# A change to a kernel

A Trainium2 kernel in raw Bass. Each change is traced through the code before it is run; then its result is given, and at the end why.

## The inputs

From the reference program:

~~~python
D_MODEL = 2048
BATCH = 1
SEQ = 512
DEPTH = 1
DEC_BATCH = 8
DEC_SEQ = 8
PAST_LEN = 2048
PAGE_SIZE = 128
ATT_WIDTH = D_MODEL // 2
SSM_WIDTH = D_MODEL - ATT_WIDTH
HEAD_DIM = 128
N_ATT_HEADS = ATT_WIDTH // HEAD_DIM
SSM_GROUP = 16
N_SSM_GROUPS = SSM_WIDTH // SSM_GROUP
SSM_STATE = 64
D_FF = 4 * D_MODEL
Q_BLOCK = 128
ALPHA = (2 * DEPTH) ** 0.25
BETA = (8 * DEPTH) ** -0.25
LN_EPS = 1e-5
N_MOD = 6
IN_COLS = 3 * ATT_WIDTH + N_ATT_HEADS + SSM_WIDTH
SCALE = HEAD_DIM ** -0.5
FORGET_BIAS_LO = 2.0
FORGET_BIAS_HI = 10.0
kernel_name = "fox_s5_parallel_heads_deepnorm_adaln_step"
~~~

The reference program's inputs, by name, type and shape:

~~~text
x_prompt: float32 [1, 512, 2048]
x_sample: float32 [8, 8, 2048]
c_prompt: float32 [1, 2048]
c_sample: float32 [8, 2048]
cache_k: float32 [1, 160, 128, 8, 128]
cache_v: float32 [1, 160, 128, 8, 128]
cache_logf: float32 [1, 160, 128, 8]
state_ssm_re: float32 [1, 8, 64, 64]
state_ssm_im: float32 [1, 8, 64, 64]
page_table: int32 [8, 16]
w_ada: float32 [1, 2048, 12288]
b_ada: float32 [1, 12288]
w_in: float32 [1, 2048, 4104]
b_f: float32 [1, 8]
w_o: float32 [1, 2048, 2048]
a_re: float32 [1, 64, 64]
a_im: float32 [1, 64, 64]
log_dt: float32 [1, 64]
b_re: float32 [1, 64, 64, 16]
b_im: float32 [1, 64, 64, 16]
c_re: float32 [1, 64, 16, 64]
c_im: float32 [1, 64, 16, 64]
d_skip: float32 [1, 64, 16]
w_glu: float32 [1, 64, 16, 32]
b_glu: float32 [1, 64, 32]
ln1_g: float32 [1, 2048]
ln1_b: float32 [1, 2048]
w_up: float32 [1, 2048, 8192]
w_down: float32 [1, 8192, 2048]
ln2_g: float32 [1, 2048]
ln2_b: float32 [1, 2048]
~~~

## The kernel

This version passes the check below. Parts that the changes do not touch are left out, as marked.

~~~python
import math
from contextlib import ExitStack
import concourse.bass as bass
from concourse import mybir
ALU = mybir.AluOpType
ACT = mybir.ActivationFunctionType
AX = mybir.AxisListType
F32 = mybir.dt.float32
F32R = mybir.dt.float32r
I32 = mybir.dt.int32
P = 128
D = 2048
KC = D // P
SEQ = 512
NB = 8
NQ = 8
NS = NB * NQ
NT = SEQ // P
TILES = NT + 1
# ... lines 20 to 25 left out
G = 64
GC = 16
NST = 64
T = 8
NCH = SEQ // T
NJ = NCH + NB
GP = G // 2
# ... lines 33 to 47 left out
GK = 2
CW = 512
# ... lines 50 to 61 left out
def program(nc, a, o):
    with ExitStack() as ctx:
        base = 16512
        end = 229368
        def at(name, shape, off, dt=F32):
            n = 4
            for s in shape[1:]:
                n *= s
# ... lines 70 to 77 stand in the diff
                  "s_done": ("p_s", 32), "n_acc": ("p_acc", 8), "n_ev": ("p_n", 32), "mx": ("lf_w", 1),
                  "d_const": ("hsel", 1), "totl": ("lf_e", 1), "offs": ("f_acc", 1), "D": ("lg", 1),
                  "D_out": ("v_out", 64), "exp": ("p_T", 32), "pt_t": ("p_t", 32), "pt_ev": ("kout", 8),
                  "o_n": ("kturn", 8), "o_T": ("tokT", 3), "o_ev": ("lfT", 1), "z2": ("lfo", 1),
# ... lines 82 to 91 stand in the diff
            return REUSED[name][1] if name in REUSED else 0
        def S(name):
            if name in REUSED:
                name = REUSED[name][0]
            if name not in sems:
                sems[name] = ctx.enter_context(nc.semaphore(name))
            return sems[name]
# ... lines 99 to 106 left out
        W0 = 20224
# ... lines 108 to 138 left out
        R0 = X0 + 73728
# ... lines 140 to 191 left out
        def split_act(e, g, gl, first, hid):
# ... lines 193 to 195 left out
            nc.scalar.activation(whi[gl % NW][:, :, :], rawt(g)[:, :, :], ACT.Copy).then_inc(S("w_hi"), 1)
        def split_dve(e, g, gl):
            e.wait_ge(S("w_hi"), g + 1)
            nc.vector.tensor_tensor(wlo[gl % NW][:, :, :], rawt(g)[:, :, :],
                                    whi[gl % NW][:, :, :].bitcast(F32), ALU.subtract).then_inc(S("w_lo"), 1)
# ... lines 201 to 204 left out
        def pe_chunk(e, c, g0, gl0, kinds, nk, hi, lo, sm, free, after=None, need=None, close=True, end=None,
                     tiles=range(TILES), where=bank):
# ... lines 207 to 237 left out
        def norm_dve(e, own, name, src, t, wait, rnd=0, dst=None, st=None):
# ... lines 239 to 261 left out
        def norm2_act(e, t, rnd):
            r = tile_rows(t)
            v = (rstd[0:r, 0:1], soft[0:r, 6:7])[rnd - 1]
            e.wait_ge(S("a_var"), TILES + 2 * t + rnd)
# ... lines 266 to 269 left out
        def turn_pe(e, name, src, t, rnd=0, only=None):
            e.wait_ge(S(name + "_xn"), TILES * rnd + t + 1)
# ... lines 272 to 286 left out
        def turn_keep(e, t):
            for i, (tt, q) in enumerate(GROUPS):
# ... lines 289 to 296 left out
                nc.scalar.activation(dst, src, ACT.Copy).then_inc(S("a_val"), 1)
        def modulate(e, own, j):
# ... lines 299 to 309 left out
            sh = modT[:, ks, 1:1 + NB].unsqueeze(3).to_broadcast(shape)
            own(nc.vector.tensor_tensor(v, v, sc, ALU.mult))
            nc.vector.tensor_tensor(v, v, sh, ALU.add).then_inc(S("m_val"), 1)
            for k in (4 * j + 1, 4 * j + 3):
                e.wait_ge(S("m_hi"), k + j + 1)
                nc.vector.tensor_tensor(xlo[:, k, :], xv[:, k, :], xhi[:, k, :].bitcast(F32),
                                        ALU.subtract).then_inc(S("m_low"), 1)
            e.wait_ge(S("m_hi"), 5 * j + 5)
            nc.vector.tensor_tensor(xsm[:, ks, NS:2 * NS], xsv[:, ks, :], xsm[:, ks, 0:NS].bitcast(F32),
                                    ALU.subtract).then_inc(S("m_low"), 1)
        def modulate_high(e, j):
            for k in range(4 * j, 4 * j + 4):
                e.wait_ge(S("m_val"), k + j + 1)
                nc.scalar.activation(xhi[:, k, :], xv[:, k, :], ACT.Copy).then_inc(S("m_hi"), 1)
            e.wait_ge(S("m_val"), 5 * j + 5)
            ks = slice(4 * j, 4 * j + 4)
            nc.scalar.activation(xsm[:, ks, 0:NS], xsv[:, ks, :], ACT.Copy).then_inc(S("m_hi"), 1)
        def modulate_low(e, k):
            e.wait_ge(S("m_hi"), k + k // 4 + 1)
            nc.gpsimd.tensor_tensor(xlo[:, k, :], xv[:, k, :], xhi[:, k, :].bitcast(F32),
                                    ALU.subtract).then_inc(S("m_lo"), 1)
        def turn_rows(e, own, name, shift):
            for i, (t, q) in enumerate(GROUPS):
# ... lines 333 to 340 left out
                sh = modT[:, shift * KC + 8 * q:shift * KC + 8 * q + 8, 1:1 + NB]
# ... lines 342 to 364 left out
        def turn_act(e, name, i):
            e.wait_ge(S(name + "_val"), NGR + i + 1)
            nc.scalar.activation(turn_dst(i, 0), turn_src(i), ACT.Copy).then_inc(S(name + "_hi"), 1)
        def turn_pool(e, name, i):
            e.wait_ge(S(name + "_hi"), i + 1)
            nc.gpsimd.tensor_tensor(turn_dst(i, 1), turn_src(i), turn_dst(i, 0).bitcast(F32),
                                    ALU.subtract).then_inc(S(name + "_lo"), 1)
# ... lines 372 to 376 left out
        ADB0 = [16 * len(range(3 + i, ADA1 * KC // GK, 6)) for i in range(3)]
# ... lines 378 to 444 left out
        def ada_slot(e, x):
# ... lines 446 to 450 left out
            for q in (2 * ph, 2 * ph + 1) if x < NGP else ():
                g = (n - ADA1) * NGC + q
                e.wait_ge(S(f"adb_full{g % 3}"), ADB0[g % 3] + 16 * (g // 3) + 16)
# ... lines 454 to 475 left out
        def p_sp(e):
            e.wait_ge(S("w_used"), NGT)
            e.wait_ge(S("fcum"), 1)
            for r in (0, 32):
                e.dma_start(nraw[r:r + H, :], nfc[:, 0:SEQ]).then_inc(S("bf_in"), 16)
# ... lines 481 to 511 left out
        def p_pool(e):
# ... lines 513 to 517 left out
            for k in range(8):
                e.dma_start(u_d[k * P:k * P + P, :, NCH:NJ], usb[:, k, :, :]).then_inc(S("usb_out"), 16)
# ... lines 520 to 523 left out
            for t in range(NT):
                e.wait_ge(S("kout"), 2 * t + 2)
                e.dma_start(o["k_prompt"][0, 0, t * P:t * P + P].rearrange("s h d -> s (h d)"),
                            kout[t][:, :]).then_inc(S(f"k_out{t % 2}"), 16)
# ... lines 528 to 533 left out
            sh = [P, GP, GC]
# ... lines 535 to 544 left out
            e.wait_ge(S("cc"), 2)
            for i in range(2):
                done = ("Y_re", "Y_im")[i]
                for k in range(2):
                    gs = slice(GH * k, GH * k + GH)
                    sh = [P, GH, T, GC]
# ... lines 551 to 556 left out
                    nc.gpsimd.tensor_tensor(y, y, ytmp[:, :, :, :], (ALU.add, ALU.subtract)[i]).then_inc(S(done), 1)
                    e.wait_ge(S(done), k + 1)
        def p_pe(e):
# ... lines 560 to 596 left out
            def values(h):
                e.wait_ge(S("p_T"), 4 * h + 4)
                if h >= 1:
                    e.wait_ge(S("cc"), 2)
# ... lines 601 to 635 left out
            for h in range(H):
# ... lines 637 to 639 left out
                if h == 1:
                    e.wait_ge(S("c_raw"), 256)
# ... lines 642 to 647 left out
        def p_dve(e):
# ... lines 649 to 656 left out
            e.wait_ge(S("bf_in"), 48)
# ... lines 658 to 660 left out
            nc.vector.tensor_tensor(nhl[lo, :], nraw[lo, :], nhl[lo, :].bitcast(F32), ALU.subtract).then_inc(
# ... lines 662 to 705 left out
        def p_act(e):
            def keys(n):
                t, hh = n // 2, n % 2
                e.wait_ge(S("kturn"), n + 1)
                nc.scalar.activation(kout[t][:, hh * 512:hh * 512 + 512], ps[6 + n % 2][:, :], ACT.Copy).then_inc(
# ... lines 711 to 728 left out
            def turned(h, tiles):
                for i in tiles:
                    n = 4 * h + i
                    e.wait_ge(S("p_t"), n + 1)
                    nc.scalar.activation(pT[h % 2][:, 0:i + 1, i * P:i * P + P],
                                         ps[4 + i % 2][:, 0:(i + 1) * P].rearrange("p (k n) -> p k n", n=P),
                                         ACT.Copy).then_inc(S("p_T"), 1)
            exps(0, range(NT))
            shares(0)
            for h in range(H):
# ... lines 739 to 749 left out
                if h == 1:
                    for i in range(2):
# ... lines 752 to 754 left out
                        nc.scalar.activation(cc[:, i], cT, ACT.Copy, scale=(1.0, -1.0)[i]).then_inc(S("cc"), 1)
                if h == H - 1:
                    e.wait_ge(S("powers"), 1)
                    nc.scalar.activation(ps[3][:, :], PR[:, :, :, :].rearrange("p i g t -> p (i g t)"), ACT.Copy).then_inc(
                        S("prp"), 1)
                e.wait_ge(S("p_acc"), h + 1)
                nc.scalar.activation(qT[:, h, :], ps[6 + h % 2][:, :], ACT.Copy).then_inc(S("p_o"), 1)
        kpad_d = scratch("kpad_d", (G, GC, 15 * GC))
        zs_d = scratch("zs_d", (AW, T, NJ))
        GH = GP // 2
        NX = GP // 2
        Y = [at(f"Y{i}", [P, GP, T + 1, GC], W0 + 18432 * i) for i in range(2)]
# ... lines 767 to 773 stand in the diff
        Hd = at("Hd", [P, 2, GP, NJ], W0 + 92160)
        craw = at("craw", [P, 2, 4, P], W0 + 36864)
        Kst = at("Kst", [32, GP, T * GC], W0 + 92160)
        Kbd = at("Kbd", [P, 2, GP, 32], W0 + 75776)
        zt = at("zt", [P, 8, 112], W0 + 83968)
        U = at("U", [P, G, NJ], W0 + 55296)
# ... lines 780 to 783 left out
        wbd = at("wbd", [P, 8, 2, P], W0 + 110592)
        zg = at("zg", [P, 8, T * NJ], W0 + 55296)
        Hst = at("Hst", [P, NCH + 1, 2, GP], R0 + 16384)
        bb = at("bb", [P, 2, GP, GC], W0 + 111104)
        bt = at("bt", [P, 2, GP, GC], W0 + 40960)
        cc = at("cc", [P, 2, GP, GC], W0 + 115200)
        Mb = [at(f"Mb{i}", [P, 8, P], R0 + 33280 + 4096 * i) for i in range(3)]
        P9 = at("P9", [P, T + 1, 2, GP], R0 + 49664)
        PR = at("PR", [P, 2, GP, T], R0 + 56064)
        hs = at("hs", [P, 2, NB, GP], R0 + 47616)
        prm = at("prm", [P, 16, GP], R0 + 51968)
        rt = at("rt", [P, 2, 2, GP], R0 + 54016)
        prmr = at("prmr", [GP, 2, P], R0 + 54528)
        h0 = at("h0", [P, 2, NB, GP], R0 + 45568)
        bgi = at("bgi", [8, 2, 8, GC], R0 + 58112)
        bgT = at("bgT", [P, 2, 8], R0 + 59392)
        d32 = at("d32", [32, GP], R0 + 59776)
        d32i = at("d32i", [GP, 32], R0 + 59904)
        ldi = at("ldi", [1, G], R0 + 60032)
# ... lines 803 to 808 stand in the diff
        XP = 8
        GLN = T * NJ // 2
# ... lines 811 to 817 stand in the diff
        GR = GK0 + 14
        assert GR + 4 == NGC * (ADA - ADA1)
        def adw_buf(g):
            return adw[g % 3] if g < GR else adx[g - GR]
# ... lines 822 to 825 left out
        K_TURN = {3: ADA2 + 1, 7: ADA2 + 2}
        K_MOD = {4: ADA2 + 1}
        def adw_load(e, g):
# ... lines 829 to 835 stand in the diff
                e.wait_ge(S("ada_g"), p - 1)
            if g < GR:
                e.wait_ge(S(f"adb_full{g % 3}"), ADB0[g % 3] + 16 * (g // 3) + 16)
            for k2 in range(GK):
                k = q * GK + k2
# ... lines 841 to 853 left out
        def adw_part(e, p):
            e.wait_ge(S("ada_used"), NGC * (p + 1))
            nc.scalar.activation(gparw[p % 2][:, :], ps[4 + p % 2][:, :], ACT.Copy).then_inc(S("ada_g"), 1)
# ... lines 857 to 872 left out
        def s_sp(e):
            p_done(e)
            for g in range(GW, GW + 3):
                adw_load(e, g)
            for i, n in enumerate(["state_ssm_re", "state_ssm_im"]):
                for k in range(2):
                    e.dma_start(h0r[:, i, k, :], a[n][0, 4 * k:4 * k + 4].rearrange(
                        "b (gp r) n -> (b gp) (r n)", r=2)).then_inc(S("prm_in"), 16)
            for g in range(GW + 3, GW + 8):
                adw_load(e, g)
# ... lines 883 to 897 stand in the diff
                for t in range(T):
                    e.dma_start(zs_d[256 * q:256 * q + 256].rearrange("(g e) t j -> t e g j", e=GC)[t],
                                Z[t * GC:t * GC + GC, 16 * q:16 * q + 16, :]).then_inc(S("z_out"), 16)
            def z_load(q):
                e.wait_ge(S("z_out"), 128 * q + 128)
                e.wait_ge(S("y_acc"), 4 * q + 4)
                e.dma_start(zg[:, 2 * q:2 * q + 2, :], zs_d[256 * q:256 * q + 256].rearrange(
                    "(k f) t j -> f k (t j)", f=P)).then_inc(S("zg_in"), 16)
            for b in range(8):
# ... lines 907 to 910 left out
                for s in range(T):
                    w = (T - 1 - s) * GC
                    e.dma_start(Mb[b % 3][s * GC:s * GC + GC, :, :],
# ... lines 914 to 920 stand in the diff
                                        a["w_glu"][0][:, :, i * GC:(i + 1) * GC].rearrange(
                                            "(k r) c e -> r c k e", r=8)[r]).then_inc(S("wbd"), 16)
                if b == 4:
# ... lines 924 to 929 left out
            for i, n in enumerate(["ssm_re", "ssm_im"]):
# ... lines 931 to 933 left out
                e.dma_start(o[n + "_prompt"][0, 0].rearrange("(gp r) n -> gp (r n)", r=2),
                            hout[0:GP, i, 2, :]).then_inc(S("st_out"), 16)
# ... lines 936 to 943 left out
            e.wait_ge(S("zg_in"), 64)
            e.wait_ge(S("st_out"), 96)
        def s_pe(e):
            p_done(e)
            def turn(b):
                e.wait_ge(S("X_re"), b + 1)
                e.wait_ge(S("X_im"), b + 1)
# ... lines 951 to 957 left out
            def inputs(b):
# ... lines 959 to 970 left out
                mm.then_inc(S("s_acc"), 1)
# ... lines 972 to 985 left out
            e.wait_ge(S("Kbd"), 1)
            e.wait_ge(S("s_prm"), 1)
            e.wait_ge(S("Y_re"), 2)
            e.wait_ge(S("Y_im"), 2)
            for b in range(8):
                if b >= 2:
                    e.wait_ge(S("K_ev"), b - 1)
                for q in range(4):
                    gp = 4 * b + q
                    acc = ps[6 + b % 2]
                    nc.tensor.matmul(acc[0:32, q * P:q * P + P], Kbd[:, 0, gp, :], Y[0][:, gp, 0:T, :], start=True,
                                     stop=False)
                    nc.tensor.matmul(acc[0:32, q * P:q * P + GC], dd[:, gp, :], eye16[:, :], start=False, stop=False,
                                     skip_group_check=True)
                    mm = nc.tensor.matmul(acc[0:32, q * P:q * P + P], Kbd[:, 1, gp, :], Y[1][:, gp, 0:T, :],
                                          start=False, stop=True)
                mm.then_inc(S("K_acc"), 1)
                if b < 7:
                    adw_pe(e, GK0 + 2 * b)
# ... lines 1005 to 1012 stand in the diff
            e.wait_ge(S("ada_g"), ADA - 1)
            e.wait_ge(S("ada_m"), ADA - 1)
            def states():
                e.wait_ge(S("hs"), 1)
                for i in range(2):
                    for k in range(2):
                        nc.tensor.transpose(ps[0][:, (2 * i + k) * P:(2 * i + k + 1) * P],
# ... lines 1020 to 1026 stand in the diff
                if b >= 2:
                    e.wait_ge(S("gelu"), 2 * b - 2)
                for q in range(4):
                    gp = 4 * b + q
                    acc = [ps[2 + 2 * (b % 2) + r][:, q * NJ:q * NJ + NJ] for r in range(2)]
# ... lines 1032 to 1034 left out
                    for i in range(2):
                        for r in range(2):
                            rp = slice(r * 64, r * 64 + 64)
                            mm = nc.tensor.matmul(acc[r], Y[i][rp, gp, 1:T + 1, :], Hd[rp, i, gp, :], start=False,
# ... lines 1039 to 1041 left out
            def gates(q):
                e.wait_ge(S("zg_in"), 16 * q + 16)
                if q == 0:
                    e.wait_ge(S("ada_m"), ADA)
                    e.wait_ge(S("wbd"), 256)
# ... lines 1047 to 1068 left out
        def s_pool(e):
            own = owns["pool"]
            p_done(e)
            e.dma_start(pageid[:, :], a["page_table"].rearrange("b (k o) -> (b k) o", o=1)).then_inc(S("pageid"), 16)
            e.dma_start(pages[:, :], a["page_table"].rearrange("(o b) k -> o (b k)", o=1)).then_inc(S("pages_in"), 16)
            nc.gpsimd.memset(zt[:, :, :], 0.0).then_inc(S("zt"), 1)
# ... lines 1075 to 1086 stand in the diff
            e.wait_ge(S("D_out"), B("D_out") + 16)
            e.wait_ge(S("y_acc"), 16)
            bias(e, 0)
        def x_part(e, own, b):
            gs = slice(2 * b, 2 * b + 2)
            sh = [P, 2, T, GC]
            side = b < XP
            tab = ps[3][:, :].rearrange("p (i g t) -> p i g t", i=2, g=GP) if side else PR
            pr, pi = (tab[:, k, gs, :].unsqueeze(3).to_broadcast(sh) for k in (0, 1))
            mid = [ps[2][:, i * 256:i * 256 + 256].rearrange("p (q t c) -> p q t c", q=2, t=T) if side else
                   (xtmp, xtmp2)[i][:, :, :, :] for i in (0, 1)]
            br, bi = (bb[:, k, gs, :].unsqueeze(2).to_broadcast(sh) for k in (0, 1))
# ... lines 1099 to 1101 left out
            if b:
                e.wait_ge(S("X_im"), b)
# ... lines 1104 to 1107 left out
            nc.vector.tensor_tensor(xr_, xr_, mid[0], ALU.subtract).then_inc(S("X_re"), 1)
            nc.vector.tensor_tensor(xi_, xi_, mid[1], ALU.add).then_inc(S("X_im"), 1)
# ... lines 1110 to 1127 left out
        V = nc.vector
# ... lines 1129 to 1178 left out
        def prm_powers(e, own):
            for k in range(2, T + 1):
                sh = [P, 2, GP]
# ... lines 1182 to 1188 left out
        def s_dve(e):
# ... lines 1190 to 1194 left out
            e.wait_ge(S("prp"), B("prp") + 1)
# ... lines 1196 to 1199 left out
            for b in range(2, NX):
                x_part(e, own, b)
            e.wait_ge(S("Kbd0"), 1)
            for r in range(2):
                ins = V.tensor_copy(Kbd[r * 64:r * 64 + 64, :, :, r * GC:r * GC + GC], bb[r * 64:r * 64 + 64])
            ins.then_inc(S("Kbd"), 1)
# ... lines 1206 to 1211 stand in the diff
            e.wait_ge(S("prm_T"), 2)
            nc.vector.tensor_copy(h0[:, :, :, :].rearrange("p i b g -> p (i b g)"), ps[2][:, :]).then_inc(
                S("prm_ev"), 1)
            e.wait_ge(S("prm_ev"), 2)
            e.wait_ge(S("S_ev"), NX)
            own(V.memset(Hst[:, 0, :, :], 0.0))
            sh = [P, 2, GP]
            l8r, l8i = (P9[:, T, i, :].unsqueeze(1).to_broadcast(sh) for i in (0, 1))
            V.tensor_tensor(rt[:, 0], P9[:, T], l8r, ALU.mult)
            own(V.tensor_tensor(rt[:, 1], P9[:, T], l8i, ALU.mult))
            V.tensor_tensor(L16[:, 0], rt[:, 0, 0], rt[:, 1, 1], ALU.subtract)
            own(V.tensor_tensor(L16[:, 1], rt[:, 0, 1], rt[:, 1, 0], ALU.add))
            HC = NCH // 2
            ev, od = (Sj[:, 0:NCH].rearrange("p (a b) i g -> p a b i g", b=2)[:, :, b] for b in (0, 1))
            full = [P, HC, GP]
            f8r, f8i = (P9[:, T, i, :].unsqueeze(1).to_broadcast(full) for i in (0, 1))
            tmp = Hst[:, 33:33 + HC]
            for i in (0, 1):
                ins = V.tensor_tensor(tmp[:, :, i], ev[:, :, i], f8r, ALU.mult)
            own(ins)
            own(V.tensor_tensor(od, od, tmp, ALU.add))
            for i in (0, 1):
                ins = V.tensor_tensor(tmp[:, :, i], ev[:, :, 1 - i], f8i, ALU.mult)
            own(ins)
# ... lines 1236 to 1260 stand in the diff
            own(V.tensor_tensor(hs[:, 0], hs[:, 0], Sj[:, NCH:NJ, 0, :], ALU.add))
            own(V.tensor_tensor(hs[:, 1], hs[:, 1], Sj[:, NCH:NJ, 1, :], ALU.add))
            hw = prm[:, 0:8, :]
            own(V.tensor_tensor(hw, h0[:, 1], l8i, ALU.mult))
            own(V.tensor_tensor(hs[:, 0], hs[:, 0], hw, ALU.subtract))
            own(V.tensor_tensor(hw, h0[:, 0], l8i, ALU.mult))
            V.tensor_tensor(hs[:, 1], hs[:, 1], hw, ALU.add).then_inc(S("hs"), 1)
            e.wait_ge(S("h_T"), 1)
            e.wait_ge(S("X_im"), NX)
            V.tensor_copy(hout[:, :, 0:2, :], ps[0][:, :].rearrange("p (i k n) -> p i k n", i=2, k=2)).then_inc(
                S("h_out"), 1)
            V.tensor_copy(hout[0:GP, :, 2, :], ps[1][0:GP, 0:2 * P].rearrange("p (i n) -> p i n", i=2)).then_inc(
# ... lines 1273 to 1280 left out
            V.tensor_tensor(pre[:, :, :], offs[:, :].unsqueeze(2).to_broadcast([P, H, PAGE]), pre[:, :, :],
                            ALU.subtract).then_inc(S("D"), 1)
# ... lines 1283 to 1290 left out
        def s_act(e):
            p_done(e)
            def state_inputs(b):
                if b == 0:
                    e.wait_ge(S("Y_re"), 2)
                    e.wait_ge(S("Y_im"), 2)
                e.wait_ge(S("s_acc"), b + 1)
                nc.scalar.activation(Sj[:, :, :, 2 * b:2 * b + 2].rearrange("p j i q -> p q i j"),
                                     ps[b % 2][:, 0:4 * NJ].rearrange("p (q i j) -> p q i j", q=2, i=2),
                                     ACT.Copy).then_inc(S("S_ev"), 1)
            for b in range(NX):
                e.wait_ge(S("X_t"), b + 1)
                if b >= 2:
                    e.wait_ge(S("s_acc"), b - 1)
                nc.scalar.activation(XT[b % 2][:, :, :], ps[6 + b % 2][:, :].rearrange("p (q n) -> p q n", q=4),
                                     ACT.Copy).then_inc(S("X_T"), 1)
# ... lines 1307 to 1312 left out
            state_inputs(NX - 1)
            for b in range(8):
                e.wait_ge(S("K_acc"), b + 1)
                nc.scalar.activation(Kst[:, 4 * b:4 * b + 4, :], ps[6 + b % 2][0:32, :].rearrange(
                    "p (q w) -> p q w", q=4), ACT.Copy).then_inc(S("K_ev"), 1)
                if b in K_PART:
                    adw_part(e, K_PART[b])
                if b in K_MOD:
                    adw_mod(e, K_MOD[b])
            adw_mod(e, ADA - 2)
            e.wait_ge(S("hst"), B("hst") + 1)
# ... lines 1324 to 1331 stand in the diff
                    e.wait_ge(S("h_out"), 3)
                for n in range(4 * q, 4 * q + 4):
                    k, half = n // 2, n % 2
# ... lines 1335 to 1338 left out
            for b in range(16):
                e.wait_ge(S("y_acc"), b + 1)
                zv = Z[:, 8 * (b // 2):8 * (b // 2) + 8, :].rearrange("p (q r) j -> p q r j", r=2)[:, :, b % 2, :]
                nc.scalar.activation(zv, ps[2 + b % 4][:, 0:4 * NJ].rearrange(
# ... lines 1343 to 1433 left out
        def bias(e, b):
# ... lines 1435 to 1448 left out
            nc.gpsimd.tensor_tensor(dhl[lo, :], draw[lo, :], dhl[lo, :].bitcast(F32), ALU.subtract).then_inc(
# ... lines 1450 to 1549 left out
        def kt_evac(e, i, odd):
            if i >= 2:
                e.wait_ge(S("s_done"), B("s_done") + i - 1)
            for h in range(odd, H, 2):
# ... lines 1554 to 1556 left out
                else:
                    nc.scalar.activation(KT[i % 2][:, h, :], ps[KTB[h % 4]][:, :], ACT.Copy).then_inc(S("kt_a"), 1)
        def d_act(e):
# ... lines 1560 to 1562 left out
            for i in range(NG):
# ... lines 1564 to 1569 left out
                nc.scalar.activation(sc[b % 2][:, i % KG * 512:i % KG * 512 + 512], ps[3 + i % 2][:, :],
                                     ACT.Copy).then_inc(S("s_cp"), 1)
# ... lines 1572 to 1671 left out
        feps = at("feps", [P, 1], FIN0 + 160)
# ... lines 1673 to 1728 left out
        def f_sp(e):
# ... lines 1730 to 1741 left out
            e.wait_ge(S("out"), 32 * TILES)
        def stream(e, split, chunks, evac, after=None):
# ... lines 1744 to 1756 left out
        def last_high(e, x):
            e.wait_ge(*raw_count(FG + x))
            e.wait_ge(S("w_used"), FUSED[x])
            nc.scalar.activation(FHI[x][:, :, :], raw[(FG + x) % NR][:, :, :], ACT.Copy).then_inc(S("w_hi"), 1)
        def last_low(e, x):
            e.wait_ge(S("w_hi"), FG + FS.index(x) + 1)
            nc.vector.tensor_tensor(FLO[x][:, :, :], raw[(FG + x) % NR][:, :, :], FHI[x][:, :, :].bitcast(F32),
                                    ALU.subtract).then_inc(S("w_lo"), 1)
# ... lines 1765 to 1768 left out
        def f_pool(e):
# ... lines 1770 to 1791 left out
            e.dma_start(brow[1][:, :], a["ln1_b"][:, D // 2:].to_broadcast([P, D // 2])).then_inc(S("gb_in"), 16)
            e.dma_start(grow[:, :], a["ln1_g"].to_broadcast([P, D])).then_inc(S("gb_in"), 16)
            e.dma_start(brow[0][:, :], a["ln1_b"][:, 0:D // 2].to_broadcast([P, D // 2])).then_inc(S("gb_in"), 16)
# ... lines 1795 to 1805 left out
            def gate_rows(n):
                cs = slice(n * CW, n * CW + CW)
                if n == 0:
                    e.wait_ge(S("x1_out"), 16 * TILES)
# ... lines 1810 to 1816 left out
            def last_rows():
# ... lines 1818 to 1822 left out
                e.dma_start(grow2[:, :], a["ln2_g"].to_broadcast([P, D])).then_inc(S("last_in"), 16)
                e.dma_start(brow2[:, :], a["ln2_b"].to_broadcast([P, D])).then_inc(S("last_in"), 16)
            for f in range(NF):
# ... lines 1826 to 1829 left out
                for i, t in enumerate(RT):
                    e.wait_ge(S("r_hi"), B("r_hi") + 4 * f + i + 1)
                    nc.gpsimd.tensor_tensor(rlo[f % 2][:, t, :], rv[f % 2][:, t, :],
                                            rhi[f % 2][:, t, :].bitcast(F32), ALU.subtract).then_inc(S("r_lo"), 1)
# ... lines 1834 to 1845 left out
        def mix_high(e, parts):
            for i in parts:
                dst, src = mix_part(i, 0)
                nc.scalar.activation(dst, src, ACT.Copy).then_inc(S("mix_hi"), 1)
        def mix_low(e, eng, parts, done):
            for i in parts:
                e.wait_ge(S("mix_hi"), B("mix_hi") + i + 1)
                dst, src = mix_part(i, 1)
                eng.tensor_tensor(dst, src, mix_part(i, 0)[0].bitcast(F32), ALU.subtract).then_inc(S(done), 1)
        def mix_ready(e):
            e.wait_ge(S("mix_lo_v"), B("mix_lo_v") + 6)
        def f_act(e):
# ... lines 1858 to 1861 left out
            def sample_low(ch):
                _, c, g0, ng, n = ch
                e.wait_ge(S("w_used"), g0 + ng)
                nc.scalar.activation(yt[0:NS, NT, n * CW:n * CW + CW], ps[bank_b(4, c)][64:128, :],
                                     ACT.Copy).then_inc(S("half"), 1)
# ... lines 1867 to 1904 left out
            def evac_f(ch):
                kind, c, g0, ng, x = ch
                e.wait_ge(S("w_used"), g0 + ng)
                if kind == "down":
                    e.wait_ge(S("csm_used"), 4 * x[0] + x[1])
                    nc.scalar.activation(csm[:, :], ps[bank(4, c)][64:128, :], ACT.Copy).then_inc(S("half"), 1)
# ... lines 1911 to 1918 left out
                def high(i):
                    e.wait_ge(S("r_sq"), B("r_sq") + 4 * f + i + 1)
                    nc.scalar.activation(rhi[f % 2][:, RT[i], :], rv[f % 2][:, RT[i], :],
                                         ACT.Copy).then_inc(S("r_hi"), 1)
                relu(RT[0])
                nc.scalar.activation(csu[:, :], ps[bank(4, c)][64:128, :], ACT.Copy).then_inc(S("half"), 1)
# ... lines 1925 to 1931 left out
            def split_f(g):
                if g in TURN_AT:
                    f = TURN_AT[g]
                    e.wait_ge(S("rs_T"), f + 1)
                    nc.scalar.activation(rsm[f % 2][:, :, 0:NS], ps[bank(0, up_chunk(f))][:, 0:4 * NS].rearrange(
                        "p (k n) -> p k n", k=4), ACT.Copy).then_inc(S("rs_hi"), 1)
# ... lines 1938 to 2088 left out
        def f_dve(e):
# ... lines 2090 to 2103 left out
            def second_scale(t):
                r = tile_rows(t)
                e.wait_ge(S("a_std"), TILES + 2 * t + 2)
# ... lines 2107 to 2119 left out
            def ln2(t):
                r = tile_rows(t)
                y = yt[0:r, t, :]
                e.wait_ge(S("a_std"), TILES + 2 * t + 1)
# ... lines 2124 to 2129 left out
            def ln3(t):
# ... lines 2131 to 2135 left out
                if t:
                    e.wait_ge(S("a_xn"), TILES + t)
# ... lines 2138 to 2189 left out
            e.wait_ge(S("x1_out"), 16 * TILES)
# ... lines 2191 to 2244 left out
            def split_f(g):
                if g in TURN_AT:
                    f = TURN_AT[g]
                    e.wait_ge(S("rs_hi"), f + 1)
                    V.tensor_tensor(rsm[f % 2][:, :, NS:], ps[bank(0, up_chunk(f))][:, 0:4 * NS].rearrange(
                        "p (k n) -> p k n", k=4), rsm[f % 2][:, :, 0:NS].bitcast(F32), ALU.subtract).then_inc(
# ... lines 2251 to 2262 left out
            V.memset(feps[:, :], EPS).then_inc(S("feps"), 1)
# ... lines 2264 to 2295 left out
            def centre(i):
# ... lines 2297 to 2305 left out
                V.scalar_tensor_tensor(znorm[i % 2][0:r, :], yt[0:r, t, :], fmean[0:r, i % 2:i % 2 + 1],
                                       grow2[0:r, :], ALU.add, ALU.mult).then_inc(S("fin_z"), 1)
            def finish(i):
# ... lines 2309 to 2311 left out
                e.wait_ge(S("fin_z"), B("fin_z") + i + 1)
# ... lines 2313 to 2329 left out
        def _(e):
            e.dma_start(crow[0:1, :], a["c_prompt"]).then_inc(S("c_in"), 16)
            e.dma_start(crow[1:1 + NB, :], a["c_sample"]).then_inc(S("c_in"), 16)
            e.dma_start(badar[:, :], a["b_ada"].rearrange("o (k p) -> (o k) p", p=P)).then_inc(S("bada_in"), 16)
            e.dma_start(bf[:, :], a["b_f"].rearrange("o h -> h o")).then_inc(S("bf_in"), 16)
# ... lines 2335 to 2349 left out
            for x in range(len(PJ) * NGC):
                for g in (2 * x, 2 * x + 1) if x < NGP else ():
# ... lines 2352 to 2354 left out
                    e.dma_start(adr[g % 3][:, :, :], ada_src(n, q)).then_inc(S(f"adb_full{g % 3}"), 16)
# ... lines 2356 to 2364 left out
        def _(e):
# ... lines 2366 to 2402 left out
            nc.gpsimd.tensor_tensor(wfl[:, :, 0:H], wfr[:, :, :], wfh[:, :, 0:H].bitcast(F32),
                                    ALU.subtract).then_inc(S("wf"), 1)
# ... lines 2405 to 2408 left out
            for c, (kind, col, half) in enumerate(PJ):
# ... lines 2410 to 2414 left out
                if kind == "u":
                    for t in range(NT):
                        e.wait_ge(S(f"out{t}"), c + 1)
                        r0 = half * CW + t * P
                        e.dma_start(u_d[r0:r0 + P, :, 0:NCH], ust[:, t, :, :]).then_inc(S("ust_out"), 16)
# ... lines 2420 to 2450 left out
        def _(e):
            e.wait_ge(S("c_in"), 32)
# ... lines 2453 to 2455 left out
            for n in range(ADA1):
# ... lines 2457 to 2459 left out
                nc.scalar.activation(gpart[n % 2][:, :], ps[n % 2][:, :], ACT.Copy).then_inc(S("ada_g"), 1)
# ... lines 2461 to 2477 left out
            for g in range(NGT + LAG):
                if 6 <= g < NGP + 6 and (g - 6) % 4 == 0:
                    n = ADA1 + (g - 6) // 4
                    e.wait_ge(S("ada_used"), NGC * (n + 1))
                    nc.scalar.activation(gpart[n % 2][:, :], ps[5 + n % 2][:, :], ACT.Copy).then_inc(S("ada_g"), 1)
                if g >= NGC + LAG - 1 and (g - LAG + 1) % NGC == 0:
# ... lines 2484 to 2488 left out
                    nc.scalar.activation(csum[c % 2][:, :], ps[bank(4, c)][64:128, :], ACT.Copy).then_inc(S("half"), 1)
# ... lines 2490 to 2500 left out
        def _(e):
# ... lines 2502 to 2505 left out
            e.wait_ge(S("bada_in"), 16)
# ... lines 2507 to 2534 left out
            e.wait_ge(S("wf"), 1)
# ... lines 2536 to 2557 left out
        def _(e):
# ... lines 2559 to 2566 left out
            e.wait_ge(S("scT"), 1)
            def first_norm(t):
                norm_dve(e, own, "a", xrow[t % 2], t,
                         lambda: e.wait_ge(S(f"x_in{t % 2}"), 16 * (t // 2) + 16)).then_inc(S("a_xn"), 1)
# ... lines 2571 to 2584 stand in the diff
            split_dve(e, 0, 0)
            split_dve(e, 1, 1)
            e.wait_ge(S("f_acc"), 1)
            e.wait_ge(S("bf_in"), 16)
# ... lines 2589 to 2595 left out
            own(nc.vector.scalar_tensor_tensor(lf3[:, :], lf1[:, :], -1.0, fcum[:, :], ALU.add, ALU.subtract))
# ... lines 2597 to 2634 left out
    arrays, ins, outs = {}, {}, {}
# ... lines 2636 to 2638 left out
        ins[name] = nc.dram_tensor(f"in_{name}", x.shape, mybir.dt.from_np(x.dtype), kind="ExternalInput").ap()
# ... lines 2640 to 2644 left out
~~~

## The check

Each version is built for the chip and then run in the instruction-level simulator with its race detector on. The run must end, and the outputs must be finite and agree with the reference within bounds. A version can fail by a data race, a semaphore race, a deadlock, NaN or inf, wrong values, a read of memory that it has not written, or a refusal by the build. The simulator fills memory that was never written with NaN and refuses most reads of bytes that still belong to an earlier tile.

## Change 1, to the kernel above

~~~diff
--- before.py
+++ after.py
@@ -70,8 +70,8 @@
             assert base + off + n <= end, (name, base + off + n, end)
             return nc.alloc_sbuf_tensor_at(name, shape, dt, offset=base + off)
         REUSED = {"page0": ("ada_full0", 176), "page1": ("ada_full1", 176), "page2": ("ada_full2", 176),
-                  "page3": ("adb_full0", 864), "page4": ("c_raw", 256), "page5": ("c_in", 32),
-                  "page6": ("bada_in", 16), "page7": ("adb_full1", 848), "page8": ("bf_in", 48),
+                  "page3": ("adb_full0", 848), "page4": ("c_raw", 256), "page5": ("c_in", 32),
+                  "page6": ("bada_in", 16), "page7": ("adb_full1", 816), "page8": ("bf_in", 48),
                   "page9": ("U_in", 128), "page10": ("prm_in", 160), "page11": ("bt_in", 32),
                   "kt_a": ("ada_g", 24), "kt_v": ("ada_m", 24), "kturn_d": ("ada_t", 24),
                   "page_used": ("ada_used", 192), "s_cp": ("p_exp", 32), "s_mx": ("p_mx", 32),
@@ -82,10 +82,10 @@
                   "mix_hi": ("X_re", 16), "mix_lo": ("X_im", 16), "mix_lo_v": ("silu", 1), "x1": ("X_t", 16), "r_hi": ("X_T", 16),
                   "r_lo": ("s_acc", 16), "r_sq": ("S_ev", 16), "y_row": ("y_acc", 16), "y_out": ("gelu", 16),
                   "y_acc2": ("glu", 16), "qz0": ("gain", 1), "qz": ("powers", 1), "draw0": ("bb", 1),
-                  "raw_full3": ("k_out", 32), "raw_full4": ("zg_in", 64), "raw_full5": ("adb_full2", 832),
+                  "raw_full3": ("k_out", 32), "raw_full4": ("zg_in", 64), "raw_full5": ("adb_full2", 816),
                   "p_sum": ("scT", 1), "selj": ("lf_l", 1), "x1_in": ("wf_in", 16), "g2_in": ("gb_in", 48), "fin_q": ("sig", 16),
                   "fin_std": ("s_prm", 1), "fin_m": ("K_ev", 8), "fin_s": ("K_acc", 8), "fin_y": ("m_val", 20),
-                  "fin_z": ("h_T", 1), "feps": ("wf", 1), "prp": ("cc", 2), "hst": ("cc", 4), "scan_end": ("cc", 3)}
+                  "fin_z": ("h_T", 1), "feps": ("wf", 1), "prp": ("cc", 2), "hst": ("cc", 3), "scan_end": ("cc", 4)}
         sems = {}
         owns = {}
         def B(name):
@@ -767,7 +767,7 @@
         Sj = at("Sj", [P, NJ, 2, GP], W0 + 36864)
         ytmp = at("ytmp", [P, GH, T, GC], W0 + 36864)
         bbt = at("bbt", [P, GP, GC], W0 + 119296)
-        dd = at("dd", [32, GP, 32], W0 + 115200)
+        dd = at("dd", [32, GP, 32], W0 + 110592)
         expi = at("expi", [P, GP], R0 + 61056, I32)
         expw = at("expw", [P, 3, GP], R0 + 60672)
         Z = at("Z", [P, G, NJ], W0 + 36864)
@@ -803,6 +803,7 @@
         eye16 = at("eye16", [32, GC], R0 + 60288)
         dT = at("dT", [32, GC], R0 + 60352)
         L16 = at("L16", [P, 2, GP], R0 + 60416)
+        L32 = at("L32", [P, 2, GP], R0 + 60672)
         h0r = at("h0r", [P, 2, 2, P], R0 + 16384)
         hout = at("hout", [P, 2, 3, P], W0 + 118784)
         zr = at("zr", [P, 8, T, NJ], R0 + 16384)
@@ -811,7 +812,7 @@
         adw = [at(f"adw{i}", [P, GK, CW], R0 + 33280 + 4096 * i) for i in range(3)]
         gparw = [at(f"gparw{i}", [P, CW], pos[0] + 2048 * i) for i in range(2)]
         assert pos[0] + 4096 <= W0
-        adx = [at(f"adx{i}", [P, GK, CW], W0 + 73728 + 4096 * i) for i in range(4)]
+        adx = [at(f"adx{i}", [P, GK, CW], W0 + x) for i, x in enumerate((83968, 88064, 118784, 114688))]
         selj = at("selj", [P, 32], FIN0)
         GW = 2 * NGP
         GK0 = GW + NX - 2
@@ -829,7 +830,7 @@
             if GW + 3 <= g < GR:
                 e.wait_ge(S("ada_used"), ADA1 * NGC + g - 2)
             e.dma_start(adw_buf(g)[:, :, :], ada_src(ORD[ADA1 + g // NGC], g % NGC)).then_inc(
-                S(f"adb_full{g % 3}"), 16)
+                S(f"adb_full{g % 3}") if g < GR else S("adx_full"), 16)
         def adw_pe(e, g):
             p, q = ADA1 + g // NGC, g % NGC
             if q == 0 and p >= ADA2 + 2:
@@ -883,15 +884,20 @@
             e.wait_ge(S("zt"), 1)
             e.dma_start(kpad_d.rearrange("g c w -> (g c) w").rearrange("(p x) w -> p x w", p=P)[:, :, 0:112],
                         zt[:, :, :]).then_inc(S("k_out"), 16)
+            e.wait_ge(S("k_out"), 16)
             for g in range(GW + 8, GR):
                 adw_load(e, g)
-            e.wait_ge(S("k_out"), 16)
+                if g == GK0 + 5:
+                    e.wait_ge(S("s_acc"), NX)
+                    e.wait_ge(S("X_im"), NX)
+                    e.wait_ge(S("Y_re"), 2)
+                    e.wait_ge(S("Y_im"), 2)
+                if g >= GK0 + 5 and (g - GK0) % 2 == 1 and g < GK0 + 12:
+                    adw_load(e, GR + (g - GK0 - 5) // 2)
             e.wait_ge(S("K_ev"), 8)
             e.dma_start(kpad_d.rearrange("(gp r) c w -> (r c) gp w", r=2)[:, :, 112:240], Kst[:, :, :]).then_inc(
                 S("k_out"), 16)
             e.wait_ge(S("ada_used"), NGC * ADA - 4)
-            for g in range(GR, GR + 4):
-                adw_load(e, g)
             e.wait_ge(S("k_out"), 32)
             def z_store(q):
                 e.wait_ge(S("gelu"), 4 * q + 4)
@@ -914,7 +920,7 @@
                                 kpad_d[8 * b:8 * b + 8, :, w:w + P].rearrange("g c w -> c g w")).then_inc(
                         S(f"M_in{b % 3}"), 16)
                 if b == 2:
-                    e.wait_ge(S("wbd0"), 1)
+                    e.wait_ge(S("wbd0"), 2)
                     for r in range(8):
                         for i in range(2):
                             e.dma_start(wbd[r * GC:r * GC + GC, :, i, r * GC:r * GC + GC],
@@ -1005,8 +1011,7 @@
                     adw_pe(e, GK0 + 2 * b + 1)
                 if b in K_TURN:
                     adw_turn(e, K_TURN[b])
-            for g in range(GR + 1, GR + 4):
-                e.wait_ge(S(f"adb_full{g % 3}"), ADB0[g % 3] + 16 * (g // 3) + 16)
+            e.wait_ge(S("adx_full"), 64)
             e.wait_ge(S("scan_end"), B("scan_end") + 1)
             for g in range(GR, GR + 4):
                 adw_pe(e, g)
@@ -1020,7 +1025,7 @@
                                             hs[:, i, 4 * k:4 * k + 4, :].rearrange("p b g -> p (b g)"), ident[:, :])
                     mm = nc.tensor.transpose(ps[1][0:GP, i * P:i * P + P], Hst[:, NCH, i, :], ident[:, :])
                 mm.then_inc(S("h_T"), 1)
-            e.wait_ge(S("Hd"), 2)
+            e.wait_ge(S("Hd"), 4)
             e.wait_ge(S("S_ev"), NX)
             def outputs(b):
                 e.wait_ge(S(f"M_in{b % 3}"), 128 * (b // 3) + 128)
@@ -1075,12 +1080,13 @@
             nc.gpsimd.memset(Kbd[:, :, :, :], 0.0).then_inc(S("Kbd0"), 1)
             e.wait_ge(S("K_acc"), 8)
             e.wait_ge(S("s_acc"), NX)
-            nc.gpsimd.memset(wbd[:, :, :, :], 0.0).then_inc(S("wbd0"), 1)
+            nc.gpsimd.memset(wbd[:, 0:4, :, :], 0.0).then_inc(S("wbd0"), 1)
             e.wait_ge(S("pageid"), 16)
             e.indirect_dma_start(lfr[:, :, :].rearrange("p s h -> p (s h)"), None,
                                  a["cache_logf"][0].rearrange("n s h -> n (s h)"),
                                  bass.IndirectOffsetOnAxis(ap=pageid[:, 0:1], axis=0)).then_inc(S("lf_in"), 16)
             e.wait_ge(S("ada_used"), NGC * ADA)
+            nc.gpsimd.memset(wbd[:, 4:8, :, :], 0.0).then_inc(S("wbd0"), 1)
             nc.gpsimd.memset(one[:, :], 1.0).then_inc(S("one"), 1)
             e.wait_ge(S("D"), B("D") + 1)
             e.dma_start(d_d[:, :, :], pre[:, :, :]).then_inc(S("D_out"), 16)
@@ -1206,6 +1212,7 @@
             e.wait_ge(S("Y_re"), 2)
             e.wait_ge(S("Y_im"), 2)
             e.wait_ge(S("eye16"), 1)
+            e.wait_ge(S("Kbd"), 1)
             dsh = [32, GP, 32]
             V.tensor_tensor(dd[:, :, :], ident[0:32, 0:32].unsqueeze(1).to_broadcast(dsh),
                             d32[:, :].unsqueeze(2).to_broadcast(dsh), ALU.mult).then_inc(S("s_prm"), 1)
@@ -1236,25 +1243,53 @@
             V.tensor_tensor(od[:, :, 0], od[:, :, 0], tmp[:, :, 0], ALU.subtract)
             own(V.tensor_tensor(od[:, :, 1], od[:, :, 1], tmp[:, :, 1], ALU.add))
             l16r, l16i = (L16[:, i].unsqueeze(1).to_broadcast(sh) for i in (0, 1))
-            for j in range(0, NCH, 2):
-                V.tensor_tensor(rt[:, 0], Hst[:, j], l16r, ALU.mult)
-                own(V.tensor_tensor(rt[:, 1], Hst[:, j], l16i, ALU.mult))
-                own(V.tensor_tensor(rt[:, 0], rt[:, 0], Sj[:, j + 1], ALU.add))
-                V.tensor_tensor(Hst[:, j + 2, 0], rt[:, 0, 0], rt[:, 1, 1], ALU.subtract)
-                own(V.tensor_tensor(Hst[:, j + 2, 1], rt[:, 0, 1], rt[:, 1, 0], ALU.add))
-            e.wait_ge(S("K_acc"), 8)
-            e.wait_ge(S("k_out"), 32)
-            e.wait_ge(S("s_acc"), NX)
-            V.tensor_copy(Hd[:, :, :, NCH:NJ], h0[:, :, :, :].rearrange("p i b g -> p i g b"))
+            V.tensor_tensor(rt[:, 0], L16[:, :], l16r, ALU.mult)
+            own(V.tensor_tensor(rt[:, 1], L16[:, :], l16i, ALU.mult))
+            V.tensor_tensor(L32[:, 0], rt[:, 0, 0], rt[:, 1, 1], ALU.subtract)
+            own(V.tensor_tensor(L32[:, 1], rt[:, 0, 1], rt[:, 1, 0], ALU.add))
+            HQ = NCH // 4
+            o1, o3 = (Sj[:, 0:NCH].rearrange("p (a b) i g -> p a b i g", b=4)[:, :, b] for b in (1, 3))
+            wide = [P, HQ, GP]
+            w16r, w16i = (L16[:, i].unsqueeze(1).to_broadcast(wide) for i in (0, 1))
+            tmp = Hst[:, 33:33 + HQ]
+            for i in (0, 1):
+                ins = V.tensor_tensor(tmp[:, :, i], o1[:, :, i], w16r, ALU.mult)
+            own(ins)
+            own(V.tensor_tensor(o3, o3, tmp, ALU.add))
+            for i in (0, 1):
+                ins = V.tensor_tensor(tmp[:, :, i], o1[:, :, 1 - i], w16i, ALU.mult)
+            own(ins)
+            V.tensor_tensor(o3[:, :, 0], o3[:, :, 0], tmp[:, :, 0], ALU.subtract)
+            own(V.tensor_tensor(o3[:, :, 1], o3[:, :, 1], tmp[:, :, 1], ALU.add))
+            l32r, l32i = (L32[:, i].unsqueeze(1).to_broadcast(sh) for i in (0, 1))
+            for j in range(0, NCH, 4):
+                V.tensor_tensor(rt[:, 0], Hst[:, j], l32r, ALU.mult)
+                own(V.tensor_tensor(rt[:, 1], Hst[:, j], l32i, ALU.mult))
+                own(V.tensor_tensor(rt[:, 0], rt[:, 0], Sj[:, j + 3], ALU.add))
+                V.tensor_tensor(Hst[:, j + 4, 0], rt[:, 0, 0], rt[:, 1, 1], ALU.subtract)
+                own(V.tensor_tensor(Hst[:, j + 4, 1], rt[:, 0, 1], rt[:, 1, 0], ALU.add))
+            h4, h2 = (Hst[:, 0:NCH].rearrange("p (a b) i g -> p a b i g", b=4)[:, :, b] for b in (0, 2))
+            V.tensor_tensor(h2[:, :, 0], h4[:, :, 0], w16r, ALU.mult)
+            V.tensor_tensor(o3[:, :, 0], h4[:, :, 1], w16i, ALU.mult)
+            V.tensor_tensor(h2[:, :, 1], h4[:, :, 1], w16r, ALU.mult)
+            own(V.tensor_tensor(o3[:, :, 1], h4[:, :, 0], w16i, ALU.mult))
+            own(V.tensor_tensor(h2, h2, o1, ALU.add))
+            own(V.tensor_tensor(h2[:, :, 1], h2[:, :, 1], o3[:, :, 1], ALU.add))
+            V.tensor_tensor(h2[:, :, 0], h2[:, :, 0], o3[:, :, 0], ALU.subtract).then_inc(S("hst"), 1)
+            e.wait_ge(S("hst"), B("hst") + 1)
             he, ho = (Hst[:, 0:NCH].rearrange("p (a b) i g -> p a b i g", b=2)[:, :, b] for b in (0, 1))
             V.tensor_tensor(ho[:, :, 0], he[:, :, 0], f8r, ALU.mult)
             V.tensor_tensor(od[:, :, 0], he[:, :, 1], f8i, ALU.mult)
             V.tensor_tensor(ho[:, :, 1], he[:, :, 1], f8r, ALU.mult).then_inc(S("scan_end"), 1)
             own(V.tensor_tensor(od[:, :, 1], he[:, :, 0], f8i, ALU.mult))
             own(V.tensor_tensor(ho, ho, ev, ALU.add))
-            V.tensor_tensor(ho[:, :, 1], ho[:, :, 1], od[:, :, 1], ALU.add).then_inc(S("hst"), 1)
-            own(V.tensor_tensor(ho[:, :, 0], ho[:, :, 0], od[:, :, 0], ALU.subtract))
-            V.tensor_copy(Hd[:, 0, :, 0:NCH], Hst[:, 0:NCH, 0, :].rearrange("p j g -> p g j")).then_inc(S("Hd"), 1)
+            e.wait_ge(S("K_acc"), 8)
+            e.wait_ge(S("k_out"), 32)
+            e.wait_ge(S("s_acc"), NX)
+            V.tensor_copy(Hd[:, :, :, NCH:NJ], h0[:, :, :, :].rearrange("p i b g -> p i g b"))
+            hodd = Hd[:, :, :, 0:NCH].rearrange("p i g (a b) -> p i b a g", b=2)
+            V.tensor_tensor(hodd[:, 1, 1], ho[:, :, 1], od[:, :, 1], ALU.add).then_inc(S("Hd"), 1)
+            V.tensor_tensor(hodd[:, 0, 1], ho[:, :, 0], od[:, :, 0], ALU.subtract).then_inc(S("Hd"), 1)
             l8r, l8i = (P9[:, T, i, :].unsqueeze(1).to_broadcast([P, NB, GP]) for i in (0, 1))
             for i in range(2):
                 own(V.tensor_tensor(hs[:, i], h0[:, i], l8r, ALU.mult))
@@ -1324,8 +1359,10 @@
             e.wait_ge(S("K_acc"), 8)
             e.wait_ge(S("k_out"), 32)
             e.wait_ge(S("s_acc"), NX)
-            nc.scalar.activation(Hd[:, 1, :, 0:NCH], Hst[:, 0:NCH, 1, :].rearrange("p j g -> p g j"),
-                                 ACT.Copy).then_inc(S("Hd"), 1)
+            for i in range(2):
+                nc.scalar.activation(Hd[:, i, :, 0:NCH].rearrange("p g (a b) -> p g a b", b=2)[:, :, :, 0],
+                                     Hst[:, 0:NCH, i, :].rearrange("p (a b) g -> p g a b", b=2)[:, :, :, 0],
+                                     ACT.Copy).then_inc(S("Hd"), 1)
             adw_part(e, ADA - 1)
             def sigmoids(q):
                 if q == 0:
@@ -2571,14 +2608,14 @@
             first_norm(0)
             first_norm(1)
             for n in range(ADA1):
-                if 2 <= n + 1 < TILES:
-                    first_norm(n + 1)
                 e.wait_ge(S("ada_t"), n + 1)
                 m4 = modT[:, 4 * n:4 * n + 4, :]
                 own(nc.vector.tensor_reduce(
                     m4, ps[2 + n % 2][:, :].rearrange("p (b j i) -> p b i j", b=4, j=4)[:, :, 0:9, :], AX.X, ALU.add))
                 nc.vector.tensor_tensor(m4, m4, badaT[:, 4 * n:4 * n + 4].unsqueeze(2).to_broadcast([P, 4, 9]),
                                         ALU.add).then_inc(S("ada_m"), 1)
+                if 2 <= n + 1 < TILES:
+                    first_norm(n + 1)
                 if n >= 4:
                     e.wait_ge(S("ada_m"), n + 1)
                     modulate(e, own, n - 4)
~~~

### Trace

1. The hunks, in order.
 - REUSED: new bases for `page3`, `page7`, `raw_full5`; `hst` and `scan_end` swap places on `cc`.
 - `dd` moves from W0+115200 to W0+110592. `L32` is new at R0+60672. The four `adx` buffers move and fill a new semaphore, `adx_full`.
 - `s_sp`: the `k_out` wait comes earlier, `adx` loads join the `adw` loop, and `wbd0` is awaited at 2.
 - `s_pe`: one `adx_full` wait of 64; `Hd` is awaited at 4.
 - `s_pool`: the `wbd` memset is split in two.
 - `s_dve`: a wait on `Kbd`, a scan by four chunks, and odd `Hd` columns written directly.
 - `s_act`: copies the even columns of both parts of `Hd`.
 - First phase DVE: `first_norm(n + 1)` moves behind `ada_m`.

2. Do the bases match the counts? `page_used` gives 192 = 8*24, so ADA=24. With `modulate(n - 4)` for j up to 3, ADA1=8, which reproduces the old bases: ADB0 is 176, 160, 160, and 128 groups divide 43/43/42, giving 864/848/832. GK0=96+14=110, so GR=124. Groups 124..127 have residues 1, 2, 0, 1. Without them the counts are 42/41/41: 176+672=848, 160+656=816, 816. All three agree.

3. `cc`: two increments by ACT, then `prp` makes 3. The DVE issues `hst` (4), waits `B("hst") + 1` = 4, then issues `scan_end` (5). ACT waits for 4 and PE for 5. Since `prp` was awaited at 3 and `hst` at 4, each level has one source. This closes.

4. Addresses relative to W0: Kbd 75776..83968, zt 83968..87552, Kst/Hd 92160..110592, bb 111104..115200, cc 115200..119296, bbt 119296..121344, wbd 110592..118784, hout 118784..121856. New `adx`: 83968..88064, 88064..92160, 118784..122880, 114688..118784. None touches Kbd or Hd.

5. May `adx` loads overwrite live bytes? zt is read by the kpad DMA, and `e.wait_ge(S("k_out"), 16)` now stands before the loop. cc is read by Pool for Y; `Y_re`, `Y_im` at 2 close it. The last 512 bytes of bb lie under `adx3` and are read by the copy into Kbd, which SP does not await by name. `adx3` is loaded at g=GK0+11=121, after `adw_load(121)` waited `ada_used` >= 64+119, so group 118 is used. Group 118 is `adw_pe(e, GK0 + 2 * b)` at b=4, behind PE's wait on `Kbd`. The copy is finished. At the first trip, g=115, group 112 (b=1) is already used, also behind `Kbd`.

6. The trips g=115, 117, 119, 121 load GR..GR+3 once each. Four increments of 16 make 64, and PE waits for all 64, so partial counts from several DMAs cannot mislead it. The Trainium skill (DMA: Bandwidth & Descriptors) says that only the full count means landed data. The other tenants of 88064..92160 and 121344..122880 are in left-out lines; the added waits on `s_acc` and `X_im` at NX cover the stages of the X pipeline.

7. `dd` over bb: the DVE waits `Kbd` >= 1 before writing dd, and all `x_part` calls are earlier on DVE. Every dd matmul ends before `K_acc` reaches 8, and only then does Pool clear `wbd[:, 0:4]`, exactly 110592..114688. The other half, 114688..118784, is cleared after `ada_used` >= 192, when `adx3` is consumed. SP awaits both before the wbd DMA. hout overlaps `adx2`, but is written after `h_T`, raised by transposes behind those matmuls; the TensorE page states that matmuls complete in program order. Closed.

8. Could SP now block PE? SP reaches b == 2 after `ada_used` >= 188. `wbd0`=2 needs 192, which needs PE past `adx_full` (issued earlier) and `scan_end`. `scan_end` now precedes the DVE's `k_out` 32 wait. No cycle appears here.

9. Scan arithmetic. Odd rows of `Sj` hold od[m], with H[2m+2] = L16 H[2m] + od[m]. o3 gains L16*o1: real subtracts o1i*w16i, imaginary adds o1r*w16i. L32 is the square of L16. Trips j=0, 32, 60 write rows 4, 36, 64 from Sj rows 3, 35, 63. tmp uses rows 33..48 and its last read is under `own` before row 36 is written. Rows 2, 6, ..., 62 become L16*h4 + o1, with o3 free as scratch after the loop. Signs are right, and dependent steps are separated by `own`.

10. The last h2 write carries `hst`, awaited before `he` is read. ACT reads only even Hst rows while the DVE writes odd rows, so the bytes are disjoint. Hd odd columns: `hodd[:, 1, 1]` has shape [P, 32, 32], matching `ho[:, :, 1]`. DVE gives 2 increments and ACT 2, total 4 as awaited. Both sides wait `K_acc`, `k_out` and `s_acc` first. Sample columns are written by DVE before its `Hd` increments.

11. `L32` takes 256 bytes over `expw`, whose uses are in left-out lines. It follows the powers and the whole X stage, so no later reader is shown.

12. First phase: at n=1 the DVE formerly ran `first_norm(2)` before `ada_t` >= 2; now after. Does something before that `ada_t` need the norm? ACT serves both the norm (`a_var` to `a_std`) and the `gpart` copy. If ACT handled norm n+1 before copying `gpart[n % 2]`, or PE turned tile 2 first, a cycle would form. Those lines, 2457-2459 and 2507-2557, are left out, so this stays open. The printed data consumers, `modulate` from n=4, are untouched; all norms are issued by n=3.

13. Forecast: a pass. The riskiest new access is the `adx3` load over the tail of bb, closed by `e.wait_ge(S("ada_used"), ADA1 * NGC + g - 2)` together with PE's `Kbd` wait. The remaining danger is a deadlock from the moved norm, followed by an unseen tenant of the new `adx` ranges. Neither is shown by a printed line.

Verdict before the run: it passes the check (chance of passing: 62 in 100).

### Result

The version passed the check. It also gave the right result on a Trainium2 chip.

## Why change 1 passed

A near version failed with a data race:

~~~text
RaceCondition: Single-core race (core 0)
WRITE(dd_130) without proper synchronization with prior op READ(bb_149) which is DVE instruction #551, but this WRITE is only synchronized with DVE instructions through #548.
Prior Instruction I-26851 : DVE TensorCopy wait:S[Kbd0]>=1 out=[dt.float32@Kbd_137_set:[[2048, 64], [32, 64], [1, 16]]] in=[dt.float32@bb_149_set:[[1024, 64], [1, 1024]]] 
Current Instruction I-26856 : DVE TensorTensor wait:S[eye16]>=1 out=[dt.float32@dd_130_set:[[1024, 32], [1, 1024]]] in=[dt.float32@ident_49_set:[[128, 32], [0, 32], [1, 32]], dt.float32@d32_164_set:[[32, 32], [1, 32], [0, 32]]] op=AluOpType.mult  update:S[s_prm]++1
~~~

From that version to this one:

~~~diff
--- before.py
+++ after.py
@@ -1213,4 +1213,5 @@
             e.wait_ge(S("Y_im"), 2)
             e.wait_ge(S("eye16"), 1)
+            e.wait_ge(S("Kbd"), 1)
             dsh = [32, GP, 32]
             V.tensor_tensor(dd[:, :, :], ident[0:32, 0:32].unsqueeze(1).to_broadcast(dsh),
~~~

The tightest place is `dd`, now at W0+110592. It is `[32, GP, 32]` fp32, 4096 bytes per partition, so it ends at W0+114688. `bb` holds W0+111104 to W0+115200. On partitions 0 to 31 they share 3584 bytes. At the old offset, W0+115200, `dd` began where `bb` ends.

The DVE still reads `bb` in `ins = V.tensor_copy(Kbd[...], bb[...])`, twice, just before it writes `dd`. The waits on `Y_re`, `Y_im` and `eye16` do not cover those copies. The near version shows this: the write of `dd_130` was synchronized only through DVE instruction #548, while the read of `bb_149` is #551. That instruction carries the wait on `Kbd0`, so it is likely the `r = 0` copy, on partitions 0 to 63.

The line that differs, `e.wait_ge(S("Kbd"), 1)`, waits for `ins.then_inc(S("Kbd"), 1)` on the second copy. With it the checker accepted the order.

The deciding rule comes from the message: program order on the DVE does not order this write after the read. The Trainium skill (VectorE: DVE Perf Modes) measures only a read after a write on one engine, so it does not settle this write after a read on the chip. The near version on a chip: not run.

The trace in hindsight. Step 7 decided it: it pairs `dd` with `bb` and names the wait on `Kbd` that the near version lacked. Step 13 ranks the `adx3` load over the last 512 bytes of `bb` as riskiest; that closure also holds, but the near run failed at `dd`. 

The recounts hold: bases 848, 816 and 816; four `adx_full` increments of 16; scan rows 4, 36 and 64; `Hd` at 4.

Steps 6, 11 and 12 rested partly on left-out lines: other tenants of the new `adx` ranges, readers of `expw`, and the order of the norms against `ada_t`. The pass shows no race or deadlock there in the simulator.

To carry over. When a buffer moves onto bytes that an earlier instruction of the same DVE queue still reads, look before the new write for a wait or an explicit drain that covers that reader; here it is a wait on the semaphore of the second copy. Program order on the queue did not satisfy the race detector here.
